# A change to a kernel

A Trainium2 kernel in raw Bass. Each change is traced through the code before it is run; then its result is given, and at the end why.

## The inputs

From the reference program:

~~~python
D_MODEL = 1024
BATCH = 1
SEQ = 256
DEPTH = 2
N_EVEN = (DEPTH + 1) // 2
N_ODD = DEPTH // 2
N_Q_HEADS = 8
N_KV_HEADS = 2
HEAD_DIM = 64
Q_GROUP = N_Q_HEADS // N_KV_HEADS
WINDOW = 128
ATTN_BLOCK = 128
ALIBI_MAX = 8.0
CONV_WIDTH_B = D_MODEL // 2
CONV_GROUPS_B = 8
CONV_K_B = 3
Q_DIM = N_Q_HEADS * HEAD_DIM
KV_DIM = N_KV_HEADS * HEAD_DIM
EVEN_IN = Q_DIM + 2 * KV_DIM + 3 * CONV_WIDTH_B
EVEN_MIX = Q_DIM + CONV_WIDTH_B
EVEN_SPLITS = (Q_DIM, Q_DIM + KV_DIM, Q_DIM + 2 * KV_DIM, Q_DIM + 2 * KV_DIM + CONV_WIDTH_B, Q_DIM + 2 * KV_DIM + 2 * CONV_WIDTH_B)
LRU_WIDTH = D_MODEL
LRU_HEADS = 8
LRU_HEAD_DIM = LRU_WIDTH // LRU_HEADS
CONV_K_C = 4
LRU_C = 8.0
D_FF = (D_MODEL * 7) // 2
N_EXPERTS = 8
TOP_K = 2
MOE_BLOCK = 128
NORM_EPS = 1e-6
NEG_INF = -1e30
ROPE_THETA = 10000.0
Q_BLOCK = 128
BIG = 1e9
NSA_HEADS = 8
NSA_KV_GROUPS = 2
NSA_HEADS_PER_GROUP = NSA_HEADS // NSA_KV_GROUPS
CMP_BLOCK = 32
CMP_STRIDE = 16
CMP_HIDDEN = 256
SLC_BLOCK = 64
SLC_TOPK = 16
def setup_inputs(seed=0):
    out = dict(first_inputs(seed))
    for name, value in second_inputs(seed + 1).items():
        if name != "x":
            out[name + "_2"] = value
    return out
def setup_inputs(seed=0):
    import zlib
    import numpy as np
    out = dict(_drawn_inputs(seed))
    spreads = {}
    factors = {'hy_q_gain': 6.118,
     'hy_k_gain': 2.854,
     'rg_gate_a_b': 50.456,
     'rg_gate_x_b': 28.748,
     'cmp_pos_k_2': 32.298,
     'cmp_pos_v_2': 3.238,
     'diff_lk1_2': 5.555,
     'diff_lk2_2': 8.0,
     'sgu_norm_2': 7.964,
     'b_merge_2': 8.0,
     'hy_sinks': 8.0,
     'diff_subln_2': 2.954}
    for name, (base, spread) in spreads.items():
        noise = np.random.default_rng([zlib.crc32(name.encode()), seed]).standard_normal(out[name].shape)
        drawn = base * np.exp(spread * noise) if base else spread * noise
        out[name] = __import__('jax').numpy.asarray(drawn.astype(out[name].dtype))
    for name, factor in factors.items():
        out[name] = (out[name] * factor).astype(out[name].dtype)
    return out
~~~

## The kernel

This version passes the check below. Parts that the changes do not touch are left out, as marked.

~~~python
import math
from contextlib import ExitStack
import numpy as np
import concourse.bass as bass
from concourse import mybir
F32 = mybir.dt.float32
I32 = mybir.dt.int32
U32 = mybir.dt.uint32
ACT = mybir.ActivationFunctionType
ALU = mybir.AluOpType
AX = mybir.AxisListType
P = 128
D = 1024
KT = D // P
T = 256
# ... lines 16 to 19 left out
SLOTS = 6
SLOTW = 2048
COLS = 256
NEXP = 8
NCMP = 15
CAP = 96
STEPS_1 = 3584 // COLS
STEPS_2 = 2816 // COLS
MCOLS = 512
STEPS_M = 3584 // MCOLS
MOE_SLOTS = 6 * STEPS_M
# ... lines 31 to 74 left out
def fused_two_blocks(nc, ins, out):
    L2 = ins["w_in_2"].shape[0]
    JOB = job_starts(L2)
    SLOT = slot_starts(L2)
    with ExitStack() as ctx:
        def sb(name, shape, dt=F32):
            return ctx.enter_context(nc.sbuf_tensor(name, shape, dt))
        sems = {}
        def sem(name):
            if name not in sems:
                sems[name] = ctx.enter_context(nc.semaphore(name))
            return sems[name]
# ... lines 87 to 91 left out
        TT = sb("heads_feat", [P, 6144])
        SG = sb("merge_gates", [P, 6144])
        GT = sb("gelu_tmp", [P, 2048])
        SC = sb("scores", [P, 2, 4, T])
# ... lines 96 to 119 left out
        ps = ctx.enter_context(nc.psum_tensor("ps", [P, 8, 512], F32))
# ... lines 121 to 124 left out
        hcur = TT[:, 2048:2048 + KT * CAP].rearrange("p (k c) -> p k c", k=KT)
        gcur = TT[:, 3072:3072 + T]
        ycur = TT[:, 4096:4096 + D]
        yfeat = TT[:, 5120:5120 + KT * CAP].rearrange("p (d c) -> p d c", d=KT)
# ... lines 129 to 138 left out
        HBS = SC[:, 1, :, :].rearrange("p a b -> p (a b)")[:, 0:4 * CAP].rearrange("p (f c) -> p f c", f=4)
# ... lines 140 to 144 left out
        THS = GT[:, 0:4 * CAP]
        AAS = GT[:, 1024:1024 + 4 * CAP]
# ... lines 147 to 208 left out
        for base, rows in ((0, rows_a), (P, rows_b)):
            r = base
            for name, n in rows:
# ... lines 212 to 247 left out
        def fill_slot(l, c):
            first = FILL["blocks"]
            return SLOT[f"fill_a{l}"] + c if c < first else SLOT[f"fill_b{l}"] + c - first
        def w_slot(q):
            return ring[:, q % SLOTS, :]
        def chunk(w, c0, n=COLS):
            return w.rearrange("(k p) n -> p k n", p=P)[:, :, bass.ds(c0, n)]
        def load_rows(engine, tile, base, rows, name):
            for n, count in rows:
# ... lines 257 to 262 left out
        def _(sp):
            def load(q, src, shape=None, ecount=None):
                if ecount is not None or q >= SLOTS:
                    sp.wait_ge(sem("slots_used"), q - SLOTS + 1 + (0 if ecount is None else ecount))
                dst = w_slot(q)
                if shape is not None:
                    dst = dst.rearrange("p (k n) -> p k n", k=shape)
                sp.dma_start(dst, src).then_inc(sem(f"slot_in{q % SLOTS}"), 16)
            def columns(name, w, starts):
                for i, c0 in enumerate(starts):
                    load(SLOT[name] + i, chunk(w, c0), KT)
            def up(w, e, s):
                if e is None:
                    return chunk(w, s * COLS)
                return w[bass.ds(e * KT, KT), :, bass.ds(s * COLS, COLS)].rearrange("k p n -> p k n")
            def down(w, e, s, steps):
                r = (s if e is None else e * steps + s) * COLS
                return w[bass.ds(r, COLS), :].rearrange("(f p) n -> p f n", p=P)
            def experts(wg, wu, wd):
                q0 = SLOT["moe"]
                def columns_of(w, e, s, j):
                    return w[bass.ds(e * KT + 4 * j, 4), :, bass.ds(s * MCOLS, MCOLS)].rearrange("k p n -> p k n")
                def rows_of(e, s, j):
# ... lines 286 to 305 stand in the diff
                    ec = 0
                    def step(s, b, x):
                        load(b, up(wg, e, s), KT, x)
                        load(b + 1, up(wu, e, s), KT, x)
                        load(b + 2, down(wd, e, s - 1, steps), 2, x)
                    load(q0, up(wg, e, 0), KT, ec)
                    load(q0 + 1, up(wu, e, 0), KT, ec)
                    with sp.Fori(0, (steps - 1) // 2) as i:
                        for j in range(2):
                            step(i * 2 + 1 + j, q0 + 2 + 3 * j, ec + i * 6)
                    if (steps - 1) % 2:
                        step(steps - 1, q0 + 3 * (steps - 1) - 1, ec)
                    load(q0 + 3 * steps - 1, down(wd, e, steps - 1, steps), 2, ec)
                expert(None)
            def overflow(wg, wu, wd, steps):
                def put(q, src, k, extra, wait):
                    if wait:
                        sp.wait_ge(sem("slots_used_over"), q - SLOTS + 1 + extra)
                    sp.dma_start(w_slot(q).rearrange("p (k n) -> p k n", k=k), src).then_inc(
                        sem(f"slot_in_over{q % SLOTS}"), 16)
                sp.wait_ge(sem("slots_used"), SLOT["in0"])
                with sp.Fori(0, NEXP) as e:
                    sp.wait_ge(sem("ffn_out_over"), e + 1)
                    ec = e * (3 * steps)
                    put(0, up(wg, e, 0), KT, ec, False)
                    put(1, up(wu, e, 0), KT, ec, False)
                    def step(s, b, x):
                        put(b, up(wg, e, s), KT, x, b >= SLOTS)
                        put(b + 1, up(wu, e, s), KT, x, b + 1 >= SLOTS)
                        put(b + 2, down(wd, e, s - 1, steps), 2, x, b + 2 >= SLOTS)
                    step(1, 2, ec)
                    step(2, 5, ec)
                    with sp.Fori(0, (steps - 3) // 2) as i:
                        for j in range(2):
                            step(i * 2 + 3 + j, 8 + 3 * j, ec + i * 6)
                    for s in range(3 + (steps - 3) // 2 * 2, steps):
                        step(s, 3 * s - 1, ec)
                    put(3 * steps - 1, down(wd, e, steps - 1, steps), 2, ec, True)
                sp.wait_ge(sem("slots_used_over"), 3 * steps * NEXP)
            for t in range(TT_):
                sp.dma_start(X[:, t, :], ins["x"][0, t * P:(t + 1) * P, :]).then_inc(sem("x_in"), 16)
            load_rows(sp, col_a, 0, rows_a, "params_a_in")
# ... lines 348 to 350 left out
            sp.wait_ge(sem("slots_used"), SLOT["ffn0"] + 1)
            for a, n in enumerate(("rg_gate_a_w", "rg_gate_x_w")):
                sp.dma_start(RGW[:, a, :, :], ins[n][0].rearrange("h i j -> i h j")).then_inc(sem("rg_gates_in"), 16)
# ... lines 354 to 356 left out
            moe = (ins["moe_w_gate"][0].rearrange("e (k p) n -> (e k) p n", p=P),
                   ins["moe_w_up"][0].rearrange("e (k p) n -> (e k) p n", p=P),
                   ins["moe_w_down"][0].rearrange("e f n -> (e f) n"), STEPS_1)
            experts(*moe[:3])
            sp.wait_ge(sem("overflow_known"), 1)
            with sp.If(sp.value_load(over_i[0:1, 0:1], min_val=0, max_val=1) > 0):
                overflow(*moe)
            for l in range(L2):
                columns(f"in{l}", ins["w_in_2"][l], [COLS * c for c in range(5)] + [1304 + COLS * c for c in range(6)])
                def fills(cs):
                    for c in cs:
                        load(fill_slot(l, c), chunk(ins["w_in_2"][l], 1304 + COLS * (6 + c)) if c < N_Z else
                             chunk(ins["w_merge_2"][l], COLS * (c - N_Z)), KT)
                fills(range(FILL["blocks"]))
                for i, w in enumerate((ins["cmp_k_w1_2"][l], ins["cmp_v_w1_2"][l])):
                    for h in range(2):
                        load(SLOT[f"cmp{l}"] + 2 * i + h, chunk(w[h * D:(h + 1) * D, :], 0), KT)
                fills(range(FILL["blocks"], N_Z + 12))
                for n, i in enumerate(BRANCH_ORDER):
                    w = ins[("w_branch_a_2", "w_branch_b_2", "w_branch_c_2")[i]][l]
                    for h in range(2):
                        load(SLOT[f"branch{l}"] + 2 * n + h, chunk(w, 512 * h, 512), 4)
                columns(f"out{l}", ins["w_out_2"][l], [COLS * c for c in range(4)])
                ffn(f"ffn{1 + l}", ins["w_ffn1_2"][l], ins["w_ffn3_2"][l], ins["w_ffn2_2"][l], STEPS_2)
            for t in range(TT_):
                sp.wait_ge(sem("y_ready"), t + 1)
                sp.dma_start(out[0, t * P:(t + 1) * P, :], XN[:, t, :]).then_inc(sem("y_out"), 16)
            sp.wait_ge(sem("y_out"), 16 * TT_)
        @block.gpsimd
        def _(pool):
# ... lines 387 to 400 left out
            def rows():
                for l in range(L2):
                    v, sub = lrow(l)
                    for i, n in enumerate(("diff_lq1_2", "diff_lk1_2", "diff_lq2_2", "diff_lk2_2")):
                        row(v[:, i, :], ins[n][l], "rows_in")
                    row(sub, ins["diff_subln_2"][l], "rows_in")
                pool.dma_start(router_w[:, :, :], ins["moe_router"][0].rearrange("(k p) n -> p k n", p=P)).then_inc(
                    sem("rows_in"), 16)
                pool.dma_start(posi[:, :], ins["positions_2"].rearrange("o (t p) -> p (o t)", p=P),
                               allow_slow_non_contiguous=True).then_inc(sem("rows_in"), 16)
            powers, halves = [0], [0]
            def moe_consts():
                pool.wait_ge(sem("rg_z_ready"), 8)
                make(pool.iota(iotac, pattern=[[1, CAP]], base=0, channel_multiplier=0,
# ... lines 415 to 419 left out
            def power(out_, in_, name):
# ... lines 421 to 423 left out
                pool.tensor_tensor(out_, in_, mhalf[:, 0:in_.free_size()] if len(shape) == 2 else
# ... lines 425 to 454 left out
            def turn(name):
                if name == "norm":
                    t = halves[0] % 2
                    power(rstd[:, t:t + 1], ms[:, t:t + 1], name)
                    halves[0] += 1
                elif name == "hy_heads":
                    power(hrs, hms, name)
                else:
                    power(vrs, vms, name)
# ... lines 464 to 474 left out
        def _(pe):
            n_act, n_dve, n_slot = [0], [0], [0]
            def act_job(emit, slot_job=False):
# ... lines 478 to 480 left out
                emit(ps[:, n % 2, :]).then_inc(sem("slots_used" if slot_job else "act_full"), 1)
                n_act[0] += 1
            def dve_job(emit, slot_job=False):
# ... lines 484 to 486 left out
                emit(ps[:, 2 + n % 2, :]).then_inc(sem("slots_used" if slot_job else "dve_full"), 1)
                n_dve[0] += 1
            def slot():
                q = n_slot[0]
                pe.wait_ge(sem(f"slot_in{q % SLOTS}"), 16 * (q // SLOTS + 1))
# ... lines 492 to 552 left out
            def start_stage(i, half):
                h, n = h_of(i), n_act[0]
                banks = [ps[:, (n + j) % 2, :] for j in range(2)]
# ... lines 556 to 558 left out
                half(h, w[0], banks[0], 0, True)
# ... lines 560 to 562 left out
                half(h, w[1], banks[1], 0, False)
                half(h, w[0], banks[0], 1, True).then_inc(sem("slots_used"), 1)
                half(h, w[1], banks[1], 1, False).then_inc(sem("slots_used"), 1)
                n_act[0] += 2
            def out_stage(lhs):
                ws = []
                for t in range(TT_):
                    for c in range(4):
                        if t == 0:
                            ws.append(slot().rearrange("p (k n) -> p k n", k=KT))
                        for k in range(KT):
                            mm = pe.matmul(ps[:, 4 + 2 * t + c // 2, (c % 2) * COLS:(c % 2 + 1) * COLS],
                                           lhs(k, t, c == 0), ws[c][:, k, :], start=(k == 0), stop=(k == KT - 1))
                        if t == 1:
                            mm.then_inc(sem("slots_used"), 1)
                        elif c == 3:
                            mm.then_inc(sem("y_first_full"), 1)
            steps_done, experts_done = [0], [0]
            def landed(q, rounds, over=""):
                pe.wait_ge(sem(f"slot_in{over}{q % SLOTS}"), rounds * 16 + 16 * (q // SLOTS + 1))
                return w_slot(q)
            def gate_up(q, s, rounds, wait, rhs=hT, n=T, over=""):
                for b in range(2):
                    w = landed(q + b, rounds, over).rearrange("p (k n) -> p k n", k=KT)
                    if b == 0 and wait is not None:
                        pe.wait_ge(sem("hidden_ready" + over), wait)
                    bank = ps[:, 2 * (s % 2) + b, :]
# ... lines 590 to 593 left out
                    mm.then_inc(sem("slots_used" + over), 1)
            def down(q, s, rounds, ready, start, stop, over=""):
                w = landed(q, rounds, over).rearrange("p (f n) -> p f n", f=2)
                pe.wait_ge(sem("hidden_ready" + over), ready)
                for f in range(2):
                    for t in range(TT_):
                        for h in range(2):
                            mm = pe.matmul(ps[:, 4 + 2 * t + h, :], HB[:, s % 2, f, t * P:(t + 1) * P],
                                           w[:, f, h * 512:(h + 1) * 512],
                                           start=(start and f == 0), stop=(stop and f == 1))
                mm.then_inc(sem("slots_used" + over), 1)
            def down_last(q, s):
                qs = (q, q + 1)
                w = []
                for t in range(TT_):
                    for j in range(2):
                        if t == 0:
                            w.append(landed(qs[j], 0).rearrange("p (f n) -> p f n", f=2))
                            pe.wait_ge(sem("hidden_ready"), steps_done[0] + s + j + 1)
                        for f in range(2):
                            for h in range(2):
                                mm = pe.matmul(ps[:, 4 + 2 * t + h, :], HB[:, (s + j) % 2, f, t * P:(t + 1) * P],
                                               w[j][:, f, h * 512:(h + 1) * 512], start=False, stop=(j == 1 and f == 1))
                        if t == 1:
                            mm.then_inc(sem("slots_used"), 1)
                        elif j == 1:
                            mm.then_inc(sem("y_first_full"), 1)
            def ffn(name, steps, after):
                q0 = SLOT[name]
                assert q0 == n_slot[0]
                a0, y0 = steps_done[0], experts_done[0]
# ... lines 625 to 628 left out
                feature_half(h, w[0], ps[:, 0, :], 0, True)
                norm(after, 1)
                w.append(landed(q0 + 1, 0).rearrange("p (k n) -> p k n", k=KT))
                feature_half(h, w[1], ps[:, 1, :], 0, False)
                for b in range(2):
                    feature_half(h, w[b], ps[:, b, :], 1, b == 0).then_inc(sem("slots_used"), 1)
                gate_up(q0 + 2, 1, 0, a0 if a0 else None)
                if y0:
                    pe.wait_ge(sem("ffn_out"), y0)
                down(q0 + 4, 0, 0, a0 + 1, True, False)
                with pe.Fori(0, (steps - 3) // 2) as i:
                    for j in range(2):
                        s = 2 + j
                        gate_up(q0 + 3 * s - 1, s, i, a0 + s - 1 + i * 2)
                        down(q0 + 3 * s + 1, s - 1, i, a0 + s + i * 2, False, False)
                for s in range(2 + (steps - 3) // 2 * 2, steps):
                    gate_up(q0 + 3 * s - 1, s, 0, a0 + s - 1)
                    if s < steps - 1:
                        down(q0 + 3 * s + 1, s - 1, 0, a0 + s, False, False)
                down_last(q0 + 3 * steps - 2, steps - 2)
                n_slot[0] += 3 * steps
                steps_done[0] += steps
                experts_done[0] += 1
# ... lines 652 to 665 stand in the diff
                                    mm = pe.matmul(ps[c:c + 64, bank, m * CAP:(m + 1) * CAP],
# ... lines 667 to 678 stand in the diff
                                    mm = pe.matmul(ps[c:c + 64, 4 + d // 4, (d % 4) * CAP:(d % 4 + 1) * CAP],
                                                   w[:, f, d * P + c:d * P + c + 64], HBS[:, 2 * j + f, :],
                                                   start=False, stop=(j == 1 and f == 1), skip_group_check=True)
# ... lines 682 to 688 stand in the diff
                def scatter(t, e):
# ... lines 690 to 721 stand in the diff
                with pe.Fori(0, NEXP) as e:
                    es, ea = e * (3 * steps // SLOTS), e * steps
                    pe.wait_ge(sem("ffn_out_over"), e + 1)
                    gate_up(0, 0, es, None, over=o)
                    gate_up(2, 1, es, None, over=o)
                    down(4, 0, es, ea + 1, True, False, o)
                    with pe.Fori(0, (steps - 2) // 2) as i:
                        for j in range(2):
                            s = 2 + j
                            x = ea + i * 2
                            gate_up(3 * s - 1, s, es + i, s - 1 + x, over=o)
                            down(3 * s + 1, s - 1, es + i, s + x, False, False, o)
                    down(3 * steps - 1, steps - 1, es, steps + ea, False, True, o)
            def ffn_drained():
                pe.wait_ge(sem("hidden_ready"), steps_done[0])
            units = [0]
            def attention(q_of, k_of, v_of, dv, kinds, between=None):
                u0 = units[0]
                todo = [(kd, t, g) for kd in range(kinds) for t in range(TT_) for g in range(2)]
                def scores(i):
                    kd, t, g = todo[i]
                    u = u0 + i
# ... lines 744 to 746 left out
                    for i_ in range(4):
                        h = HEAD_AT[4 * g + i_]
                        mm = pe.matmul(ps[:, 4 + 2 * (u % 2) + i_ // 2, (i_ % 2) * T:(i_ % 2) * T + nk],
# ... lines 750 to 753 left out
                if between is not None:
                    between(-1)
                for i, (kd, t, g) in enumerate(todo):
# ... lines 757 to 769 left out
                    if between is not None:
# ... lines 771 to 844 left out
            for half_ in range(2):
                pe.wait_ge(sem("selection_ready"), half_ + 1)
                for k in range(KT):
                    def gather(bank):
                        for t in range(TT_):
                            mm = pe.matmul(bank[:, 0:4 * CAP], XN[:, t, k * P:(k + 1) * P],
# ... lines 851 to 855 left out
            for e in range(NEXP):
                def turned(bank):
                    for t in range(TT_):
                        mm = pe.transpose(bank[0:CAP, t * P:(t + 1) * P], SELG[:, t, e, :], ident[:, :])
# ... lines 860 to 866 left out
            for l in range(L2):
# ... lines 868 to 894 left out
                def emit(bank):
                    for k in range(8):
                        for j in range(4):
# ... lines 898 to 900 left out
                            if k == 7 and j < 3:
                                mm.then_inc(sem("slots_used"), 1)
# ... lines 903 to 1009 left out
        def _(act):
            n_job = [0]
            n_full = [0]
            def drain(move, q=None):
                n = n_job[0]
                if q is None:
                    n_full[0] += 1
                    act.wait_ge(sem("act_full"), n_full[0])
                else:
                    act.wait_ge(sem("slots_used"), q + 1)
                move(ps[:, n % 2, :]).then_inc(sem("act_drained"), 1)
                n_job[0] += 1
            def copy(out_, in_):
                return act.activation(out_, in_, ACT.Copy)
# ... lines 1024 to 1028 left out
            def norm(first_sem, first, second_sem, second):
                act.wait_ge(sem(first_sem), first)
                sum_squares(0)
                act.wait_ge(sem("rstd_ready"), norm_powers[2 * norms[0]] + 1)
                act.activation(XN[:, 0, :], X[:, 0, :], ACT.Copy, scale=rstd[:, 0:1]).then_inc(sem("xn_ready"), 1)
                act.wait_ge(sem(second_sem), second)
                sum_squares(1)
                norms[0] += 1
            steps_done = [0]
            def step(s, q, ready, n=512, over=""):
                act.wait_ge(sem("slots_used" + over), q + 1)
                if ready is not None:
                    act.wait_ge(sem("gate_ready" + over), ready)
                act.activation(TH[:, s % 2, :], ps[:, 2 * (s % 2), 0:n], ACT.Tanh, scale=0.5).then_inc(
                    sem("tanh_ready" + over), 1)
            def ffn(name, steps):
                q0, a0 = SLOT[name], steps_done[0]
                step(0, q0, a0 - 1 if a0 else None)
                step(1, q0 + 2, a0 if a0 else None)
                with act.Fori(0, (steps - 2) // 2) as i:
                    for j in range(2):
                        s = 2 + j
                        step(s, q0 + 3 * s - 1 + i * 6, a0 + s - 1 + i * 2)
                for s in range(2 + (steps - 2) // 2 * 2, steps):
# ... lines 1053 to 1084 stand in the diff
                    es, ea = e * (3 * steps), e * steps
                    act.wait_ge(sem("ffn_out_over"), e + 1)
                    step(0, 0 + es, None, over=o)
                    step(1, 2 + es, None, over=o)
                    with act.Fori(0, (steps - 2) // 2) as i:
                        for j in range(2):
                            s = 2 + j
                            step(s, 3 * s - 1 + es + i * 6, s - 1 + ea + i * 2, over=o)
            units = [0]
            def attention(kinds, sinks=False, between=None):
                u0 = units[0]
                todo = [(kd, t, g) for kd in range(kinds) for t in range(TT_) for g in range(2)]
                def exps(i):
                    kd, t, g = todo[i]
                    u = u0 + i
                    nk = P * (t + 1)
                    act.wait_ge(sem("maxima_ready"), u + 1)
                    for h in range(4):
                        ins_ = act.activation(SC[:, u % 2, h, 0:nk], SC[:, u % 2, h, 0:nk], ACT.Exp,
                                              bias=nmx[:, u % 2, h:h + 1], accum_out=sm[:, u % 2, h:h + 1])
                    ins_.then_inc(sem("probs_ready"), 1)
                    if sinks:
                        act.activation(ske[:, u % 2, :], sks[:, u % 2, :], ACT.Exp).then_inc(sem("sinks_ready"), 1)
                exps(0)
                if between is not None:
                    between(-1)
                for i, (kd, t, g) in enumerate(todo):
# ... lines 1112 to 1118 left out
                    if between is not None:
# ... lines 1120 to 1124 left out
            def hy_in(i):
                c = HY_ORDER[i]
                if i < 3:
                    drain(lambda bank: copy(QKV[:, :, c * COLS:(c + 1) * COLS],
                                            bank.rearrange("p (t n) -> p t n", t=2)), SLOT["hy_in"] + i)
                else:
                    drain(lambda bank: copy(HYC[:, 2 * (c - 3):2 * (c - 3) + 2, :],
                                            bank.rearrange("p (m n) -> p m n", m=2)), SLOT["hy_in"] + i)
# ... lines 1133 to 1136 left out
            act.activation(HCOL[:, 0:na], COL[:, 0:na], ACT.Copy, scale=0.5).then_inc(sem("half_cols"), 1)
            act.activation(HCOL[:, P:P + nb], COL[:, P:P + nb], ACT.Copy, scale=0.5).then_inc(sem("half_cols"), 1)
# ... lines 1139 to 1149 left out
            def x_part(c):
                drain(lambda bank: copy(RX[:, 2 * c:2 * c + 2, 3:259], bank.rearrange("p (m n) -> p m n", m=2)),
                      SLOT["rg_x"] + c)
            def y_part(c):
                def move(bank):
                    copy(PJ[:, 512 * c:512 * c + 512], bank)
                    return act.activation(RG[:, 512 * c:512 * c + 512], bank, ACT.Square, scale=math.sqrt(0.044715))
                drain(move, SLOT["rg_y"] + c)
            def y_tanh(c):
                act.wait_ge(sem("rg_gelu_in"), c + 1)
                g = RG[:, 512 * c:512 * c + 512]
                act.activation(g, g, ACT.Tanh, scale=GELU_C).then_inc(sem("rg_gelu_tanh"), 1)
# ... lines 1162 to 1164 left out
            def gate_part(h):
                def gates_of(bank):
                    act.activation(TR[:, h, :], bank[:, 0:T], ACT.Tanh, scale=0.5, bias=half("rg_gate_a_b", h))
                    return act.activation(TI[:, h, :], bank[:, T:2 * T], ACT.Tanh, scale=0.5, bias=half("rg_gate_x_b", h))
# ... lines 1169 to 1172 left out
                act.activation(TA[:, h, :], TR[:, h, :], ACT.Exp, scale=n4sp[:, h:h + 1], bias=n4sp[:, h:h + 1])
                act.activation(SQ[:, h * T:(h + 1) * T], TR[:, h, :], ACT.Tanh, scale=sp4[:, h:h + 1],
# ... lines 1175 to 1188 left out
            for e in range(NEXP):
                drain(lambda bank: copy(GM[0:CAP, e * T:(e + 1) * T], bank[0:CAP, 0:T]))
            moe()
# ... lines 1192 to 1198 left out
            for l in range(L2):
                norm("x_first_ready" if l else "scatter_added", 3 + 2 * l if l else 2 * NEXP + 2, "ffn_out", 2 + l)
# ... lines 1201 to 1217 left out
                for c in range(11):
                    inputs(c, SLOT[f"in{l}"] + c)
                drain(lambda bank: act.activation(GA[:, :, :], bank[:, 0:48].rearrange("p (t n) -> p t n", t=2),
                                                  ACT.Tanh, scale=0.5))
                filled = [0]
                def fill(count):
                    for _ in range(count):
                        c = filled[0] - N_Z
                        def move(bank):
                            for m in range(2):
                                x = act.activation(SGv[:, 2 * c + m, :], bank[:, m * T:(m + 1) * T], ACT.Tanh,
                                                   scale=0.5, bias=half("b_merge_2", 24 * l + 2 * c + m))
                            return x
                        if c < 0:
                            def z_part(bank, i=filled[0]):
                                z = bank.rearrange("p (t n) -> p t n", t=2)
                                copy(PJ2[:, :, 2816 + COLS * i:2816 + COLS * (i + 1)], z)
                                return act.activation(GZ[:, :, COLS * i:COLS * (i + 1)], z, ACT.Square,
                                                      scale=math.sqrt(0.044715))
# ... lines 1237 to 1247 left out
                drain(lambda bank: copy(CR, bank[:, 0:COLS]), SLOT[f"cmp{l}"] + 3)
                def hidden(bank):
# ... lines 1250 to 1253 left out
                drain(hidden)
                act.wait_ge(sem("cmp_gelu_in"), l + 1)
                act.activation(GT[:, 256:376], GT[:, 256:376], ACT.Tanh, scale=GELU_C).then_inc(sem("cmp_gelu_tanh"), 1)
# ... lines 1257 to 1268 left out
                act.activation(GZ, GZ, ACT.Tanh, scale=GELU_C).then_inc(sem("sgu_gelu_tanh"), 1)
# ... lines 1270 to 1297 left out
        def _(dve):
# ... lines 1299 to 1305 left out
            def drain(move, q=None, extra=None):
                n = n_job[0]
                if q is None:
                    n_full[0] += 1
                    dve.wait_ge(sem("dve_full"), n_full[0])
                else:
                    dve.wait_ge(sem("slots_used"), q + 1)
                if extra is not None:
                    extra(ps[:, 2 + n % 2, :])
                move(ps[:, 2 + n % 2, :]).then_inc(sem("dve_drained"), 1)
                n_job[0] += 1
            norms, powers = [0], [0]
            def tt(o, a, b, op):
                return dve.tensor_tensor(o, a, b, op)
            def stt(o, a, s, b, op0, op1):
                return dve.scalar_tensor_tensor(out=o, in0=a, scalar=s, in1=b, op0=op0, op1=op1)
            def power(out_, sums, n, name, eps=EPS):
                dve.tensor_scalar(out_, sums, 1.0 / n, eps, ALU.mult, ALU.add).then_inc(sem("ms_ready"), 1)
# ... lines 1324 to 1330 left out
            def norm(gain, second=None):
# ... lines 1332 to 1337 left out
                if second is not None:
# ... lines 1339 to 1348 left out
            def y_half(t, scale):
                return stt(X[:, t, :], ps[:, 4 + 2 * t:6 + 2 * t, :].rearrange("p a b -> p (a b)"), scale, X[:, t, :],
                           ALU.mult, ALU.add)
            def first_half(scale):
                firsts[0] += 1
                dve.wait_ge(sem("y_first_full"), firsts[0])
                y_half(0, scale).then_inc(sem("x_first_ready"), 1)
            def out_stage(scale, name, gain):
                first_half(scale)
                def second():
                    dve.wait_ge(sem("slots_used"), SLOT[name] + 4)
                    y_half(1, scale).then_inc(sem("out_added"), 1)
                norm(gain, second)
            steps_done, outs_done = [0], [0]
            def step(s, q, done, n=512, over=""):
                p = s % 2
                dve.wait_ge(sem("tanh_ready" + over), done + 1)
                stt(AA[:, p, :], TH[:, p, :], 1.0, ps[:, 2 * p, 0:n], ALU.add, ALU.mult).then_inc(
                    sem("gate_ready" + over), 1)
                dve.wait_ge(sem("gate_ready" + over), done + 1)
                dve.wait_ge(sem("slots_used" + over), q + 2)
                h = HB[:, p, :, :].rearrange("p f t -> p (f t)")
                tt(h, AA[:, p, :], ps[:, 2 * p + 1, 0:n], ALU.mult).then_inc(sem("hidden_ready" + over), 1)
            def flush(gate, name, done):
                for t in range(TT_):
                    r = y_half(t, gate(t))
                r.then_inc(sem(name), 1)
                dve.wait_ge(sem(name), done)
            def ffn(name, steps):
                q0, a0 = SLOT[name], steps_done[0]
                step(0, q0, a0)
                step(1, q0 + 2, a0 + 1)
                with dve.Fori(0, (steps - 2) // 2) as i:
                    for j in range(2):
                        s = 2 + j
                        step(s, q0 + 3 * s - 1 + i * 6, a0 + s + i * 2)
                for s in range(2 + (steps - 2) // 2 * 2, steps):
                    step(s, q0 + 3 * s - 1, a0 + s)
                steps_done[0] += steps
                outs_done[0] += 1
                first_half(0.5)
                def second():
                    dve.wait_ge(sem("slots_used"), q0 + 3 * steps)
# ... lines 1392 to 1425 stand in the diff
                dve.wait_ge(sem("scatter_added"), 2 * NEXP + 2)
            def overflow(steps):
                o = "_over"
                dve.tensor_scalar(rank, rank, float(CAP), None, ALU.is_ge).then_inc(sem("beyond_cap"), 1)
                dve.wait_ge(sem("beyond_cap"), 1)
                tt(gates[:, :, :], gates[:, :, :], rank, ALU.mult).then_inc(sem("ffn_out_over"), 1)
                dve.wait_ge(sem("ffn_out_over"), 1)
                with dve.Fori(0, NEXP) as e:
                    es, ea = e * (3 * steps), e * steps
                    step(0, 0 + es, 0 + ea, over=o)
                    step(1, 2 + es, 1 + ea, over=o)
                    with dve.Fori(0, (steps - 2) // 2) as i:
                        for j in range(2):
                            s = 2 + j
                            step(s, 3 * s - 1 + es + i * 6, s + ea + i * 2, over=o)
                    dve.wait_ge(sem("slots_used_over"), 3 * steps + es)
                    flush(lambda t: gates[:, t, bass.ds(e, 1)], "ffn_out_over", e + 2)
            units = [0]
            def attention(kinds, mask_of, finish, sinks=False):
                u0 = units[0]
                todo = [(kd, t, g) for kd in range(kinds) for t in range(TT_) for g in range(2)]
                def masked(i):
# ... lines 1448 to 1455 left out
                    stt(s, ps[:, 4 + 2 * b:6 + 2 * b, :].rearrange("p a (c n) -> p (a c) n", c=2)[:, :, 0:nk],
# ... lines 1457 to 1509 left out
            for n in range(4):
# ... lines 1511 to 1513 left out
                for k in (1, 2):
                    link(stt(o, HYX[:, n, k:k + 256], COL[:, w + 4 * k + n:w + 4 * k + n + 1], o, ALU.mult, ALU.add))
# ... lines 1516 to 1524 left out
            def angles():
# ... lines 1526 to 1539 left out
                for c in (c1, c2, c3):
                    link(stt(ang, turns, -c, ang, ALU.mult, ALU.add))
# ... lines 1542 to 1564 left out
            link(stt(p_, p_, 2.0, s2_, ALU.mult, ALU.add))
# ... lines 1566 to 1580 left out
            def gelu_of(i):
                y, g = PJ[:, i * 512:(i + 1) * 512], RG[:, i * 512:(i + 1) * 512]
                dve.wait_ge(sem("act_drained"), JOB["rg_mix"] + RG_ORDER.index(f"y{i}") + 1)
                stt(g, g, 1.0, y, ALU.add, ALU.mult).then_inc(sem("rg_gelu_in"), 1)
# ... lines 1585 to 1641 left out
            dve.tensor_scalar(over_i[:, :], over_f, float(CAP), None, ALU.is_gt).then_inc(sem("overflow_known"), 1)
# ... lines 1643 to 1672 left out
            for l in range(L2):
# ... lines 1674 to 1730 left out
                dve.wait_ge(sem("act_drained"), JOB[f"hidden{l}_end"])
# ... lines 1732 to 1757 left out
                stt(GZ, GZ, 1.0, z, ALU.add, ALU.mult).then_inc(sem("sgu_gelu_in"), 1)
# ... lines 1759 to 1767 left out
                stt(z, GZ, 1.0, z, ALU.add, ALU.mult).then_inc(sem("sgu_z_ready"), 1)
# ... lines 1769 to 1777 left out
                for t in range(TT_):
                    stt(v[:, t, :], v[:, t, :], vrs[:, t, 0:1], sgn_row, ALU.mult, ALU.mult).then_inc(
# ... lines 1780 to 1820 left out
                for n, i in enumerate(BRANCH_ORDER):
# ... lines 1822 to 1825 left out
                    for c in range(4):
# ... lines 1827 to 1829 left out
                        drain(lambda bank: stt(tmp, g, 1.0, bank.rearrange("p (m t) -> p m t", m=2), ALU.add, ALU.mult),
# ... lines 1831 to 1838 left out
            for t in range(TT_):
# ... lines 1840 to 1843 left out
                stt(XN[:, t, :], X[:, t, :], rstd[:, t:t + 1], SG[:, 0:D], ALU.mult, ALU.mult).then_inc(sem("y_ready"), 1)
# ... lines 1845 to 1869 left out
~~~

## The check

Each version is built for the chip and then run in the instruction-level simulator with its race detector on. The run must end, and the outputs must be finite and agree with the reference within bounds. A version can fail by a data race, a semaphore race, a deadlock, NaN or inf, wrong values, a read of memory that it has not written, or a refusal by the build. The simulator fills memory that was never written with NaN and refuses most reads of bytes that still belong to an earlier tile.

## Change 1, to the kernel above

~~~diff
--- before.py
+++ after.py
@@ -286,20 +286,14 @@
                     return wd[bass.ds((e * (2 * STEPS_M) + s * 2 + j) * COLS, COLS), :].rearrange("(f p) n -> p f n", p=P)
                 with sp.Fori(0, NEXP) as e:
                     ec = e * MOE_SLOTS
-                    for j in range(2):
-                        load(q0 + j, columns_of(wg, e, 0, j), 4, ec)
-                    for j in range(2):
-                        load(q0 + 2 + j, columns_of(wu, e, 0, j), 4, ec)
-                    with sp.Fori(0, STEPS_M - 1) as i:
+                    with sp.Fori(0, STEPS_M) as i:
                         x = ec + i * 6
                         for j in range(2):
-                            load(q0 + 4 + j, columns_of(wg, e, i + 1, j), 4, x)
+                            load(q0 + j, columns_of(wg, e, i, j), 4, x)
                         for j in range(2):
-                            load(q0 + 6 + j, rows_of(e, i, j), 2, x)
+                            load(q0 + 2 + j, columns_of(wu, e, i, j), 4, x)
                         for j in range(2):
-                            load(q0 + 8 + j, columns_of(wu, e, i + 1, j), 4, x)
-                    for j in range(2):
-                        load(q0 + MOE_SLOTS - 2 + j, rows_of(e, STEPS_M - 1, j), 2, ec)
+                            load(q0 + 4 + j, rows_of(e, i, j), 2, x)
             def ffn(name, wg, wu, wd, steps):
                 q0 = SLOT[name]
                 def expert(e):
@@ -652,14 +646,13 @@
             def moe():
                 q0 = SLOT["moe"]
                 assert q0 == n_slot[0]
-                a0 = steps_done[0]
                 pe.wait_ge(sem("act_drained"), n_act[0])
                 pe.wait_ge(sem("dve_drained"), n_dve[0])
-                def columns_by_tokens(q, bank, rounds, name, wait):
+                def columns_by_tokens(q, bank, rounds):
                     for j in range(2):
                         w = landed(q + j, rounds).rearrange("p (k n) -> p k n", k=4)
-                        if j == 0:
-                            pe.wait_ge(sem(name), wait)
+                        if bank == 0 and j == 0:
+                            pe.wait_ge(sem("gate_sums_read"), rounds + 1)
                         for m in range(4):
                             for k in range(4):
                                 for c in (0, 64):
@@ -667,12 +660,13 @@
                                                    w[:, k, m * P + c:m * P + c + 64], hcur[:, 4 * j + k, :],
                                                    start=(j == 0 and m == 0 and k == 0), stop=(j == 1 and k == 3),
                                                    skip_group_check=True)
+                            if bank == 1 and j == 1 and m == 1:
+                                mm.then_inc(sem("up_half_full"), 1)
                         mm.then_inc(sem("slots_used"), 1)
-                def down_wide(q, rounds, ready):
+                def down_wide(q, rounds):
                     for j in range(2):
                         w = landed(q + j, rounds).rearrange("p (f n) -> p f n", f=2)
-                        if j == 0:
-                            pe.wait_ge(sem("hidden_ready"), ready)
+                        pe.wait_ge(sem("expert_hidden"), rounds * 2 + 2 + j)
                         for f in range(2):
                             for d in range(KT):
                                 for c in (0, 64):
@@ -682,7 +676,7 @@
                         mm.then_inc(sem("slots_used"), 1)
                 def turn(e):
                     pe.wait_ge(sem("expert_out_copied"), e + 1)
-                    pe.wait_ge(sem("scatter_added"), e * 2 + 1)
+                    pe.wait_ge(sem("scatter_added"), e * 2 + 2)
                     for d in range(KT):
                         mm = pe.transpose(ps[0:CAP, 6 + d // 4, (d % 4) * P:(d % 4 + 1) * P], yfeat[:, d, :], ident[:, :])
                     mm.then_inc(sem("expert_out_turned"), 1)
@@ -690,32 +684,27 @@
                     if t == 0:
                         pe.wait_ge(sem("expert_rows_copied"), e + 1)
                         pe.wait_ge(sem("gate_matrix_ready"), e + 1)
-                    elif e is not NEXP:
-                        pe.wait_ge(sem("scatter_added"), e * 2 + 2)
-                    b = 4 if t == 1 and e is NEXP else 6
+                        pe.wait_ge(sem("scatter_added"), e * 2 + 1)
                     for h in range(2):
-                        mm = pe.matmul(ps[:, b + h, :], gcur[0:CAP, t * P:(t + 1) * P],
+                        mm = pe.matmul(ps[:, (6, 2)[t] + h, :], gcur[0:CAP, t * P:(t + 1) * P],
                                        ycur[0:CAP, h * 512:(h + 1) * 512], start=True, stop=True)
                     mm.then_inc(sem("scatter_full"), 1)
+                pe.wait_ge(sem("tokens_ready"), 1)
+                pe.wait_ge(sem("expert_sums_clear"), 1)
                 with pe.Fori(0, NEXP) as e:
-                    es, done = e * (MOE_SLOTS // SLOTS), a0 + e * STEPS_M
-                    pe.wait_ge(sem("tokens_ready"), e + 1)
-                    columns_by_tokens(q0, 0, es, "gate_ready", done)
+                    with pe.Fori(0, STEPS_M) as i:
+                        n = e * STEPS_M + i
+                        columns_by_tokens(q0, 0, n)
+                        columns_by_tokens(q0 + 2, 1, n)
+                        down_wide(q0 + 4, n)
+                    scatter(0, e)
+                    scatter(1, e)
+                    pe.wait_ge(sem("tokens_ready"), e + 2)
+                    pe.wait_ge(sem("expert_sums_clear"), e + 2)
                     turn(e)
-                    columns_by_tokens(q0 + 2, 2, es, "hidden_ready", done)
-                    pe.wait_ge(sem("expert_sums_clear"), e + 1)
-                    scatter(0, e)
-                    with pe.Fori(0, STEPS_M - 1) as i:
-                        columns_by_tokens(q0 + 4, 0, es + i, "gate_ready", done + 1 + i)
-                        down_wide(q0 + 6, es + i, done + 1 + i)
-                        columns_by_tokens(q0 + 8, 2, es + i, "hidden_ready", done + 1 + i)
-                    scatter(1, e)
-                    down_wide(q0 + MOE_SLOTS - 2, es, done + STEPS_M)
-                turn(NEXP)
                 scatter(0, NEXP)
                 scatter(1, NEXP)
                 n_slot[0] += MOE_SLOTS * NEXP
-                steps_done[0] += STEPS_M * NEXP
                 experts_done[0] += 1
             def overflow(steps):
                 o = "_over"
@@ -1053,32 +1042,25 @@
                     step(s, q0 + 3 * s - 1, a0 + s - 1)
                 steps_done[0] += steps
             def moe():
-                q0, a0 = SLOT["moe"], steps_done[0]
-                def rows(e):
+                q0 = SLOT["moe"]
+                def clear_sums():
+                    act.memzero(ps[:, 4:6, 0:4 * CAP]).then_inc(sem("expert_sums_clear"), 1)
+                act.memzero(ycur).then_inc(sem("expert_rows_copied"), 1)
+                clear_sums()
+                with act.Fori(0, NEXP) as e:
+                    with act.Fori(0, STEPS_M) as i:
+                        n = e * STEPS_M + i
+                        act.wait_ge(sem("slots_used"), q0 + 2 + n * 6)
+                        act.wait_ge(sem("gate_sums_read"), n + 1)
+                        act.activation(THS, ps[:, 0, 0:4 * CAP], ACT.Tanh, scale=0.5).then_inc(sem("gate_tanh"), 1)
+                    act.wait_ge(sem("slots_used"), q0 + MOE_SLOTS + e * MOE_SLOTS)
+                    act.activation(yfeat, ps[:, 4:6, 0:4 * CAP].rearrange("p a (d c) -> p a d c", d=4),
+                                   ACT.Copy).then_inc(sem("expert_out_copied"), 1)
+                    act.wait_ge(sem("expert_out_copied"), e + 1)
+                    clear_sums()
                     act.wait_ge(sem("expert_out_turned"), e + 1)
                     act.activation(ycur[0:CAP, :], ps[0:CAP, 6:8, :].rearrange("p a b -> p (a b)"),
                                    ACT.Copy).then_inc(sem("expert_rows_copied"), 1)
-                def tanh(used, done):
-                    act.wait_ge(sem("slots_used"), used)
-                    act.wait_ge(sem("gate_ready"), done)
-                    act.activation(THS, ps[:, 0, 0:4 * CAP], ACT.Tanh, scale=0.5).then_inc(sem("tanh_ready"), 1)
-                def clear_sums():
-                    act.memzero(ps[:, 4:6, 0:4 * CAP]).then_inc(sem("expert_sums_clear"), 1)
-                act.memzero(yfeat).then_inc(sem("expert_out_copied"), 1)
-                clear_sums()
-                with act.Fori(0, NEXP) as e:
-                    es, done = e * MOE_SLOTS, a0 + e * STEPS_M
-                    tanh(q0 + 2 + es, done)
-                    rows(e)
-                    with act.Fori(0, STEPS_M - 1) as i:
-                        tanh(q0 + 6 + es + i * 6, done + 1 + i)
-                    act.wait_ge(sem("slots_used"), q0 + MOE_SLOTS + es)
-                    act.activation(yfeat, ps[:, 4:6, 0:4 * CAP].rearrange("p a (d c) -> p a d c", d=4),
-                                   ACT.Copy).then_inc(sem("expert_out_copied"), 1)
-                    act.wait_ge(sem("expert_out_copied"), e + 2)
-                    clear_sums()
-                rows(NEXP)
-                steps_done[0] += STEPS_M * NEXP
             def overflow(steps):
                 o = "_over"
                 with act.Fori(0, NEXP) as e:
@@ -1392,34 +1374,44 @@
                     y_half(1, 0.5).then_inc(sem("ffn_out"), 1)
                 return second
             def moe():
-                q0, a0 = SLOT["moe"], steps_done[0]
+                q0 = SLOT["moe"]
                 dve.memset(gcur[0:CAP, :], 0.0).then_inc(sem("gate_matrix_ready"), 1)
+                for name in ("scatter_added", "gate_sums_read", "expert_hidden"):
+                    dve.engine_nop().then_inc(sem(name), 1)
+                hidden = HBS.rearrange("p f c -> p (f c)")
                 def added(t, e):
                     dve.wait_ge(sem("scatter_full"), e * 2 + t + 1)
-                    b = 4 if t == 1 and e is NEXP else 6
-                    y = ps[:, b:b + 2, :].rearrange("p a b -> p (a b)")
+                    y = ps[:, (6, 2)[t]:(8, 4)[t], :].rearrange("p a b -> p (a b)")
                     return tt(X[:, t, :], X[:, t, :], y, ALU.add)
-                dve.engine_nop().then_inc(sem("scatter_added"), 1)
-                with dve.Fori(0, NEXP) as e:
-                    es, done = e * MOE_SLOTS, a0 + e * STEPS_M
-                    def wide(used, done):
-                        dve.wait_ge(sem("tanh_ready"), done + 1)
-                        dve.wait_ge(sem("hidden_ready"), done)
-                        stt(AAS, THS, 1.0, ps[:, 0, 0:4 * CAP], ALU.add, ALU.mult).then_inc(sem("gate_ready"), 1)
-                        dve.wait_ge(sem("gate_ready"), done + 1)
-                        dve.wait_ge(sem("slots_used"), used)
-                        tt(HBS.rearrange("p f c -> p (f c)"), AAS, ps[:, 2, 0:4 * CAP], ALU.mult).then_inc(
-                            sem("hidden_ready"), 1)
+                def tokens(e):
                     dve.tensor_copy(hcur.rearrange("p k c -> p (k c)"), HG[:, bass.ds(e * (KT * CAP), KT * CAP)]).then_inc(
                         sem("tokens_ready"), 1)
-                    wide(q0 + 4 + es, done)
+                def steps(e):
+                    with dve.Fori(0, STEPS_M) as i:
+                        n = e * STEPS_M + i
+                        dve.wait_ge(sem("gate_tanh"), n + 1)
+                        dve.wait_ge(sem("expert_hidden"), n * 2 + 1)
+                        stt(AAS, THS, 1.0, ps[:, 0, 0:4 * CAP], ALU.add, ALU.mult).then_inc(sem("gate_sums_read"), 1)
+                        dve.wait_ge(sem("gate_sums_read"), n + 2)
+                        dve.wait_ge(sem("up_half_full"), n + 1)
+                        tt(hidden[:, 0:2 * CAP], AAS[:, 0:2 * CAP], ps[:, 1, 0:2 * CAP], ALU.mult).then_inc(
+                            sem("expert_hidden"), 1)
+                        dve.wait_ge(sem("slots_used"), q0 + 4 + n * 6)
+                        tt(hidden[:, 2 * CAP:4 * CAP], AAS[:, 2 * CAP:4 * CAP], ps[:, 1, 2 * CAP:4 * CAP],
+                           ALU.mult).then_inc(sem("expert_hidden"), 1)
+                def collect(e):
                     added(0, e).then_inc(sem("scatter_added"), 1)
-                    with dve.Fori(0, STEPS_M - 1) as i:
-                        wide(q0 + 10 + es + i * 6, done + 1 + i)
                     added(1, e).then_inc(sem("scatter_added"), 1)
                     dve.tensor_copy(gcur[0:CAP, :], GM[0:CAP, bass.ds(e * T, T)]).then_inc(sem("gate_matrix_ready"), 1)
+                tokens(0)
+                with dve.Fori(0, NEXP - 1) as e:
+                    steps(e)
+                    tokens(e + 1)
+                    collect(e)
+                steps(NEXP - 1)
+                dve.engine_nop().then_inc(sem("tokens_ready"), 1)
+                collect(NEXP - 1)
                 added(0, NEXP).then_inc(sem("scatter_added"), 1)
-                steps_done[0] += STEPS_M * NEXP
                 outs_done[0] += 1
                 added(1, NEXP).then_inc(sem("ffn_out"), 1)
                 dve.wait_ge(sem("ffn_out"), outs_done[0])
~~~

### Trace

1. The hunks, in order.
- SP `experts`: one loop of 7 steps per expert; slots q0..q0+5 hold gate, gate, up, up, down, down.
- PE `columns_by_tokens`: bank 0 waits on new `gate_sums_read`; the bank 1 call has no entry wait; `up_half_full` is raised at `j == 1 and m == 1`.
- PE `down_wide`: waits `expert_hidden` ≥ 2n+2+j.
- PE `turn`: `scatter_added` ≥ 2e+2.
- PE `scatter`: t=0 into banks 6-7, t=1 into banks 2-3; one `scatter_added` wait at t=0.
- PE loop: up projection moves from bank 2 to bank 1; `turn(e)` ends the trip; `steps_done` no longer grows.
- ACT `moe`: zeroes `ycur` instead of `yfeat`; `gate_tanh`; row copy at the end of the trip.
- DVE `moe`: three `engine_nop` increments at the start; the `HBS` product split in two halves; last expert peeled.

2. Slots. `load` waits `slots_used` ≥ q−5+x and signals `slot_in{q % 6}`. With n = 7e+i, x = 42e+6i = 6n. PE `landed(q, n)` waits 16n + 16(q//6+1). Each slot is filled once per step, so the n-th fill of that slot inside the MoE matches. `MOE_SLOTS // SLOTS` = 7 = `STEPS_M`, so n equals the old `es + i`. PE consumes q0..q0+5 in load order and raises `slots_used` six times per step. The total stays 336, so the later `SLOT` values hold.

3. Gate chain. `gate_sums_read` starts at 1 from the nop. For n=0, PE waits ≥1, writes bank 0, and `slots_used` reaches q0+2. ACT waits q0+2 and ≥1, reads bank 0, writes `THS`, and `gate_tanh` becomes 1. DVE `stt` reads `THS` and bank 0, making `gate_sums_read` 2. For n=1, PE and ACT wait ≥2, so both bank 0 and `THS` have been read. For n=55 the wait is ≥56, reached after the `stt` of n=54. The ACT read and the DVE read of bank 0 are ordered by `gate_tanh`. `AAS` is rewritten after `expert_hidden` ≥ 2n+1, the second product of step n−1.

4. Can PE overwrite bank 1 in step n+1 while DVE still reads step n? `down_wide` j=1 of step n waited `expert_hidden` ≥ 2n+3. That is the nop plus both products of steps 0..n, so the reads are complete. The missing entry wait is covered by that line.

5. The new half signal. PE writes `ps[c:c + 64, bank, m * CAP:(m + 1) * CAP]` with bank 1, m = 0..3 and c in (0, 64), so columns 0:384 on all 128 partitions. In j=1, `mm.then_inc(sem("up_half_full"), 1)` sits on the last matmul of m=1. The Trainium skill, "TensorE: Matmul & The Clock Gate", states that matmuls complete in program order, so columns 0:192 are final then. PE goes straight on to m=2 and m=3: 16 matmuls into columns 192:384 of bank 1, with no wait before them.

DVE waits `gate_sums_read` ≥ n+2 and `up_half_full` ≥ n+1, then runs `tt(hidden[:, 0:2 * CAP], AAS[:, 0:2 * CAP], ps[:, 1, 0:2 * CAP], ALU.mult)`. Is this read ordered against those 16 matmuls? They end with `slots_used` = q0+4+6n, and DVE waits for that value only after the first `tt`. The other wait follows the `stt`, which depends on `slots_used` ≥ q0+2+6n alone. In the other direction, the first PE wait on this `tt` is `expert_hidden` ≥ 2n+2 in `down_wide`, after those matmuls.

Columns 0:384 fp32 are 1536 bytes, inside one 2 KiB bank, and both accesses cover all four quadrants. The Trainium skill, "PSUM — Partial Sum Buffer", says that two engines on one bank and quadrant collide even at disjoint columns, and that guards go by bank and quadrant, not by address. A TensorE write and a VectorE read of bank 1 are therefore unordered, on every schedule, from e=0, i=0.

6. The second product reads columns 192:384 after `slots_used` ≥ q0+4+6n. PE then writes banks 4-5 only, which is clean. The accumulate flags are unchanged: `start` is set once per partition half at j=0, m=0, k=0.

7. `HBS` halves. f = 0,1 are columns 0:192 and f = 2,3 are 192:384. `down_wide` j=0 reads f = 0,1 after 2n+2; j=1 reads f = 2,3 after 2n+3. The rewrite in step n+1 follows `up_half_full` ≥ n+2, raised by a matmul later than the down matmuls of step n, so program-order completion closes it. The two `expert_hidden` increments per step come from one in-order DVE queue.

8. `hcur`. `tokens(e + 1)` follows `steps(e)`, whose last wait is `slots_used` ≥ q0+4+6n with n = 7e+6; all readers of `hcur` for e are done. PE waits `tokens_ready` ≥ e+2 before the next trip. Counts: 1 + 7 copies + 1 nop = 9 = e+2 at e=7.

9. Banks 4-5. ACT copies to `yfeat` after `slots_used` ≥ q0+42(e+1), waits `expert_out_copied` ≥ e+1, then clears. PE waits `expert_sums_clear` ≥ e+2. The removed `memzero(yfeat)` explains the shift from e+2 to e+1. `yfeat` is rewritten only after ACT passed `expert_out_turned` for the previous expert. The down matmuls use `start=False` on zeros, where add and overwrite agree.

10. Scatter counts. `scatter_added` starts at 1. `scatter(0, 0)` waits `expert_rows_copied` ≥1 (zeroed `ycur`), `gate_matrix_ready` ≥1 (zeroed `gcur`) and ≥1. DVE adds twice, giving 3. `turn(0)` waits ≥2: banks 6-7 are read, and `scatter_full` = 1 showed that write done. `scatter(0, 1)` waits ≥3, freeing banks 2-3, and rows ≥2, so ACT has read banks 6-7. `ycur` is rewritten after `expert_out_turned`, later than both scatters; `gcur` after `scatter_full` ≥ 2e+2. At e=8 the waits are 9, 9 and 17, each reached. `added(0, NEXP)` makes 18 = 2·8+2. `scatter(t, e)` pairs the rows of expert e−1 with `GM` block e−1.

11. `steps_done` drops its MoE term on PE, ACT and DVE together, and the MoE no longer raises `tanh_ready`, `gate_ready` or `hidden_ready`, so later `ffn` counts agree. The `overflow` branch starts from `beyond_cap` after DVE's MoE ends. The three nops carry no data: the first uses of banks 0, 1, 2-3 and 6-7 follow PE's waits on `act_drained` and `dve_drained`. The lines that write `HG` are left out; `tokens(0)` stands where the old first copy stood, behind the memset and the nops.

12. Legality. Each new `tt` and `stt` has one PSUM input and an SBUF output. The tuples `(6, 2)[t]` and `(8, 4)[t]` take Python integers. No buffer grows, and four semaphore names are added, with the kernel's total not formable from the printed lines.

13. Weighing. The counts close for the first, middle and last trips, so no deadlock or wrong pairing shows. One fault remains: the read of `ps[:, 1, 0:2 * CAP]` released by `up_half_full` is unordered with the matmuls m=2 and m=3 into the same bank. It stands at the first step of the first expert. The bytes are disjoint, so only a check by bank sees it; the check counts PSUM bank conflicts as races. The forecast is a data race on PSUM bank 1 between TensorE and VectorE.

Verdict before the run: it fails with a data race (chance of passing: 14 in 100).

### Result

The version failed with a data race.

~~~text
PsumBankConflict: PSUM bank conflict (core 0): DVE READ(ps) and the earlier PE WRITE(ps) both use PSUM bank 1, partitions 0-31, and nothing orders them: the earlier instruction is PE instruction #1422 and engine DVE is only synchronized with PE instructions through #1411.
Prior Instruction I-2359 :  PE Matmult out=[dt.float32@ps_set+800:[[4096, 64], [1, 96]]] in=[dt.float32@heads_feat_set+2528:[[6144, 128], [1, 96]], dt.float32@weight_ring_set+9088:[[12288, 128], [1, 64]]] start_tensor_calc=False stop_tensor_calc=False tile_size=(128, 64) tile_position=(0, 0) 
Current Instruction I-7510 : DVE TensorTensor wait:S[up_half_full]>=R[DVE_tmp_7497] out=[dt.float32@scores_set+1024:[[2048, 128], [1, 192]]] in=[dt.float32@gelu_tmp_set+1024:[[2048, 128], [1, 192]], dt.float32@ps_set+512:[[4096, 128], [1, 192]]] op=AluOpType.mult  update:S[expert_hidden]++1
~~~

## Trying a fix

Step 5 found this. `ps_set+800` is bank 1, column 288, so m=3; weight offset 9088 adds k=1, c=0. #1422 is eleven past #1411, the m=1 signal. The first product needs the whole bank finished; a later wait suffices, with banks 2-7 already assigned.

~~~diff
--- before.py
+++ after.py
@@ -661,6 +661,4 @@
                                                    start=(j == 0 and m == 0 and k == 0), stop=(j == 1 and k == 3),
                                                    skip_group_check=True)
-                            if bank == 1 and j == 1 and m == 1:
-                                mm.then_inc(sem("up_half_full"), 1)
                         mm.then_inc(sem("slots_used"), 1)
                 def down_wide(q, rounds):
@@ -1394,8 +1392,7 @@
                         stt(AAS, THS, 1.0, ps[:, 0, 0:4 * CAP], ALU.add, ALU.mult).then_inc(sem("gate_sums_read"), 1)
                         dve.wait_ge(sem("gate_sums_read"), n + 2)
-                        dve.wait_ge(sem("up_half_full"), n + 1)
+                        dve.wait_ge(sem("slots_used"), q0 + 4 + n * 6)
                         tt(hidden[:, 0:2 * CAP], AAS[:, 0:2 * CAP], ps[:, 1, 0:2 * CAP], ALU.mult).then_inc(
                             sem("expert_hidden"), 1)
-                        dve.wait_ge(sem("slots_used"), q0 + 4 + n * 6)
                         tt(hidden[:, 2 * CAP:4 * CAP], AAS[:, 2 * CAP:4 * CAP], ps[:, 1, 2 * CAP:4 * CAP],
                            ALU.mult).then_inc(sem("expert_hidden"), 1)
~~~

`slots_used` at q0+4+6n comes from the last up matmul, so both products read a finished bank 1. PE reaches its `expert_hidden` wait without needing DVE's reads, so no cycle arises. The two products still release the down halves separately, and `HBS` reuse stays ordered by PE completion. The remaining risk is a fault hidden behind the first one: the early `memzero(ycur)` over a left-out alias, or banks 2-3 after the last scatter. Chance of passing: 83 in 100.

The patched version passed the check.

The run confirms that with both products behind `slots_used` ≥ q0+4+6n the check passes; it was not run on a chip. This cures the fault and keeps the two-part release of `down_wide`. It gives up overlapping the first product with m=2 and m=3. "needs the whole bank finished" holds only while both halves share bank 1: `scatter(1, e)` alone writes banks 2-3 in the loop, so one half could go there. That would need a wait on `added(1, e)`, which may still read these banks when PE starts the next expert's first step.

## Why change 1 failed

Two engines may touch one PSUM bank and quadrant only in an order that something enforces; disjoint columns give no exemption. The rule is in the Trainium skill, "PSUM — Partial Sum Buffer".

Before the change, DVE read the whole up bank only after `dve.wait_ge(sem("slots_used"), used)`, when all its matmuls were done.

That page reports an error status and mostly wrong reads for such accesses that overlap in time, and wrong reads without the error near the edge of the overlap, so a chip would be exposed too.

The trace in hindsight. Step 5 decided it, and the run of the patched version bears it out. Step 13 stated, without a printed line to rest on, that the check counts bank conflicts at disjoint bytes as races; the message bears it out. The message does not name the trip; the first step of the first expert is likely. Step 11 rested on left-out lines for `HG` and for banks 6-7, whose earlier users are not all printed. Step 12 could not form the semaphore total; the build accepted it. In the patched version the order that step 7 drew from `up_half_full` comes from `slots_used`. The trace named no second fault, and the patched version's run showed none; the forecast's worry over an alias of `ycur` rested on left-out lines.

To carry over. When a change signals part-way through a matmul group so that another engine can read PSUM early, check which bank and quadrants the remaining matmuls write. Disjoint columns of the same bank and quadrant do not separate them.
